# A change to a kernel

A Trainium2 kernel in raw Bass. Each change is traced through the code before it is run; then its result is given, and at the end why.

## The inputs

From the reference program:

~~~python
D_MODEL = 1024
BATCH = 1
SEQ = 1024
DEPTH = 1
DEC_BATCH = 8
DEC_SEQ = 4
PAST_LEN = 1024
PAGE_SIZE = 128
A_HEAD_DIM = 64
A_WIDTH = D_MODEL // 2
A_HEADS = A_WIDTH // A_HEAD_DIM
A_GROUPS = 2
A_HPG = A_HEADS // A_GROUPS
A_STATE = 64
A_CONV = 4
A_CONV_DIM = A_WIDTH + 2 * A_GROUPS * A_STATE
A_CHUNK = 128
B_CH = 16
B_WIDTH = D_MODEL // 2
B_GROUPS = B_WIDTH // B_CH
B_STATE = 64
C_HEAD_DIM = 64
C_WIDTH = D_MODEL // 2
C_HEADS = C_WIDTH // C_HEAD_DIM
C_KV_HEADS = 2
C_GQA = C_HEADS // C_KV_HEADS
C_KV_WIDTH = C_KV_HEADS * C_HEAD_DIM
WINDOW = 128
REL_BUCKETS = 32
REL_MAX_DIST = 128
D_FF = -(-8 * D_MODEL // (3 * 256)) * 256
N_BRANCH = 3
EPS = 1e-6
OFF_Z = 0
OFF_XBC = OFF_Z + A_WIDTH
OFF_DT = OFF_XBC + A_CONV_DIM
OFF_U = OFF_DT + A_HEADS
OFF_Q = OFF_U + B_WIDTH
OFF_K = OFF_Q + C_WIDTH
OFF_V = OFF_K + C_KV_WIDTH
OFF_GATE = OFF_V + C_KV_WIDTH
IN_COLS = OFF_GATE + N_BRANCH * D_MODEL
kernel_name = 'hybrid_ssd_s5_swa_step'
~~~

The reference program's inputs, by name, type and shape:

~~~text
x_prompt: float32 [1, 1024, 1024]
x_sample: float32 [8, 4, 1024]
state_ssd: float32 [1, 8, 8, 64, 64]
state_conv: float32 [1, 8, 3, 768]
state_s5_re: float32 [1, 8, 32, 64]
state_s5_im: float32 [1, 8, 32, 64]
cache_k: float32 [1, 8, 128, 2, 64]
cache_v: float32 [1, 8, 128, 2, 64]
norm1_w: float32 [1, 1024]
w_in: float32 [1, 1024, 5640]
conv_w: float32 [1, 4, 768]
conv_b: float32 [1, 768]
ssd_a_log: float32 [1, 8]
ssd_dt_bias: float32 [1, 8]
ssd_d: float32 [1, 8]
ssd_norm_w: float32 [1, 512]
s5_lam_re: float32 [1, 32, 64]
s5_lam_im: float32 [1, 32, 64]
s5_log_dt: float32 [1, 32]
s5_b_re: float32 [1, 32, 64, 16]
s5_b_im: float32 [1, 32, 64, 16]
s5_c_re: float32 [1, 32, 16, 64]
s5_c_im: float32 [1, 32, 16, 64]
s5_d: float32 [1, 32, 16]
s5_w_glu: float32 [1, 512, 1024]
attn_sinks: float32 [1, 8]
w_br_a: float32 [1, 512, 1024]
w_br_b: float32 [1, 512, 1024]
w_br_c: float32 [1, 512, 1024]
w_out: float32 [1, 1024, 1024]
norm2_w: float32 [1, 1024]
w_ffn_up: float32 [1, 1024, 5632]
w_ffn_down: float32 [1, 2816, 1024]
rel_bias: float32 [32, 8]
final_norm_w: float32 [1024]
~~~

## The kernel

This version passes the check below. Parts that the changes do not touch are left out, as marked.

~~~python
from collections import namedtuple
from contextlib import ExitStack
import math
import numpy as np
import concourse.bass as bass
from concourse import mybir
F32 = mybir.dt.float32
F32R = mybir.dt.float32r
BF16 = mybir.dt.bfloat16
ACT = mybir.ActivationFunctionType
ALU = mybir.AluOpType
AX = mybir.AxisListType
P = 128
D = 1024
SEQ = 1024
NSEQ, DSEQ = 8, 4
SMP = NSEQ * DSEQ
T = SEQ + SMP
KD = D // P
# ... lines 20 to 23 left out
HD = 64
DFF = 2816
# ... lines 26 to 47 left out
def used_columns(u):
    for p, nf in enumerate(FFN_PASSES):
# ... lines 50 to 52 left out
HALF = T // 2
CHUNK = HALF // 2
UP_PAIRS = DFF // P - 1
DOWN_TILES = [4, 6, 6, 6]
PAIRS = UP_PAIRS + 4 * len(DOWN_TILES)
# ... lines 58 to 63 stand in the diff
def order_of(x):
    return LAST_ORDER if x == PAIRS - 1 else ORDER
def done_count(x, product):
    return 7 * x + order_of(x).index(product) + 1
def depth(x):
    return 4 if x < UP_PAIRS else DOWN_TILES[(x - UP_PAIRS) // 4] // 2
# ... lines 70 to 117 left out
def build(nc, io):
# ... lines 119 to 123 left out
    SC = UO + CH
    top = ExitStack()
    ps_all = top.enter_context(nc.psum_tensor("ps", [P, 8, 512], F32))
    acc = [ps_all[:, n, :] for n in range(3)]
    bank = [ps_all[:, n, :] for n in range(8)]
    def sb(stack, name, shape, dt=F32):
        return stack.enter_context(nc.sbuf_tensor(name, shape, dt))
    def sem(name):
        return top.enter_context(nc.semaphore(name))
    HH = sb(top, "HH", [P, KD, T], F32R)
    HL = sb(top, "HL", [P, KD, T], F32R)
    WRAW = sb(top, "WRAW", [P, 2, 1024])
    WH = sb(top, "WH", [P, 2, 1024], F32R)
    WL = sb(top, "WL", [P, 2, 1024], F32R)
    GT = sb(top, "GT", [P, T])
# ... lines 139 to 145 left out
    def prm(name, a=0, n=None):
        at, width = PCOL[name]
        return PRM[:, at + a:at + (width if n is None else a + n)]
    IDENT = prm("ident")
# ... lines 150 to 204 left out
    DTT = sb(pdt, "DTT", [P, 10, 9, 8])
# ... lines 206 to 214 left out
    pd = ExitStack()
# ... lines 216 to 258 left out
    p2.close()
    p5 = ExitStack()
    SOP = sb(p5, "SOP", [P, 12, T], F32R)
    X1 = sb(p5, "X1", [P, KD, T])
    SQ5 = sb(p5, "SQ5", [P, T])
# ... lines 264 to 270 stand in the diff
    sb(p5, "padSTG", [P, 11 * T + 2 * T])
    STG = sb(p5, "STG", [P, STAGE, T], F32R)
    SAB = sb(p5, "SAB", [P, 2, HALF])
    FODD = sb(p5, "FODD", [P, T])
    RB = sb(p5, "RB", [P, 4, HALF])
    p5.close()
    p5 = ExitStack()
    sb(p5, "padFS", [P, 20 * T])
    FS = sb(p5, "FS", [P, 3, 384])
    p5.close()
    def dma_sem(name):
        return sem("dma_" + name)
    Count = namedtuple("Count", "sem base")
    def after(eng, count, value):
        eng.wait_ge(count.sem, count.base + value)
    et_half, vn_half = sem("exp_acum_half"), sem("v_new_half")
    conv_last, yn_ok = sem("conv_last_tap"), sem("y_a_normed")
# ... lines 288 to 294 stand in the diff
    SFN = {}
    def SF(name):
        return SP_[:, SFN.setdefault(name, len(SFN)), :]
    def conv_finish(dve, stt, i):
        dve.wait_ge(th_ok, i + 1)
        stt(PX[:, i, :], TH[:, i % 2, :], 1.0, CV[:, i % 2, :], ALU.add, ALU.mult).then_inc(xbc_ok, 1)
    def softplus_and_cumsum(dve, do, sync, tt, ts, stt):
# ... lines 302 to 305 left out
        do(tt(f(0)[:, 0:8, :], bank[3][:, 0:64].rearrange("p (a b) -> p a b", b=8),
              bc(prm("dt_bias").unsqueeze(1), [P, 8, 8]), ALU.add))
# ... lines 308 to 334 left out
        tt(f(6), f(5), bc(DTT[:, 9, 0, :].unsqueeze(1), [P, 9, 8]), ALU.mult).then_inc(ap_ok, 1)
# ... lines 336 to 338 left out
    pn_root, pn_rc, pn_rs = sem("norm_chunk_root_done"), sem("norm_chunk_rstd"), sem("norm_chunk_rstd_spread")
# ... lines 340 to 362 left out
    s_out = dma_sem("outputs")
# ... lines 364 to 388 left out
    s_x1s, s_x1c = Count(s_hot, 32), [Count(s_par, 16), Count(s_bc, 32), Count(s_ust, 64)]
    s_x1l = [Count(s_ks, 16), Count(s_vc, 16), Count(s_kt, 16)]
    s_wr = [Count(s, 16) for s in s_rawx]
    s_fst, s_fsl = [Count(s_xc[0], 64), Count(s_xc[1], 64), Count(s_xc[2], 128), Count(s_scv, 16)], Count(s_x[7], 32)
    s_fop = [Count(s_x[k], 32) for k in range(7)]
    wt_ok, wh_ok, wl_ok = Count(den_ok, 1), Count(us_ok, 1), Count(ar_ok, 1)
    pd, ar_used, dr = Count(bias_mm, 2), Count(step_ok, 1), Count(sem("quadrant_made"), 0)
    dd, si_ok = Count(den_inv, 1), Count(mag_ok, 1)
# ... lines 397 to 402 stand in the diff
    chain, row_tile = sem("dve_chain"), sem("row_tile_done")
    cn_sq, cn_add = sem("late_square_done"), sem("late_square_added")
    cn_used = sem("chunk_rstd_used")
    uscr = nc.dram_tensor("u_scratch", (512, T), F32, kind="Internal").ap()
# ... lines 407 to 417 left out
    def bc(a, shape):
        return a.broadcast_to(shape)
    def x1_wait(stage):
        def wait(eng, k):
            for n in range(3):
                eng.wait_ge(acc_free[n], TILE0[stage] + k + 1)
        return wait
    NORMS = [
        dict(src=lambda k: X0[:, k, :], hf=HF, weight="norm1"),
        None,
        dict(tiles=6, width=D, src=lambda k: X1[:, k, :], source_ready=x1_wait("out"), sq=[SQ5, GT], acc=AC5,
# ... lines 429 to 434 left out
    def norm_squares_act(q, beside=None):
        m = NORMS[q]
        for k in range(m["tiles"]):
# ... lines 438 to 441 left out
            nc.scalar.activation(m["sq"][k % 2][:], m["src"](k), ACT.Square).then_inc(sq_done, 1)
# ... lines 443 to 446 left out
    def y_square_act(j):
        nc.scalar.wait_ge(ya_ok, j + 1)
        nc.scalar.activation(PX[:, 8:12, y_cols(j)], PX[:, 0:4, y_cols(j)], ACT.Square).then_inc(pq_done, 1)
# ... lines 450 to 461 left out
    def y_roots_act():
        for n in range(3):
            mean = y_spread_at(n)[:, 0:CHUNKS[n][1]]
            nc.scalar.wait_ge(rs_sq, n + 1)
            nc.scalar.activation(mean, mean, ACT.Ln, bias=prm("eps")).then_inc(log_ok, 1)
        for n in range(3):
            mean = y_spread_at(n)[:, 0:CHUNKS[n][1]]
            nc.scalar.wait_ge(log_ok, n + 1)
            nc.scalar.activation(mean, mean, ACT.Exp, scale=-0.5).then_inc(rs_all, 1)
# ... lines 471 to 504 left out
    def x_first_square(eng, k):
        eng.wait_ge(x_loaded(0, k), 16)
        if k % 2 == 0:
            nc.scalar.activation(x_square_at(0, k), X0[:, k, 0:384], ACT.Square).then_inc(pq_done, 1)
# ... lines 509 to 533 left out
                last = nc.tensor.matmul(x_sums_at(0)[:, j:j + 1], x_square_at(0, k)[:, P * j:P * j + P], prm("ones", 0, 1),
                                        start=(k == 1 and j == 0), stop=k == KD - 1, skip_group_check=True)
# ... lines 536 to 543 left out
    def x_root_act(n):
        nc.scalar.wait_ge(pn_sum, n + 1)
        parts = [(P, 3 * n, 3 * n + 3)] if n < 2 else [(P, 6, 8), (SMP, 8, 9)]
        for rows, a, b in parts:
            nc.scalar.activation(RC[0:rows, a:b], x_sums_at(n)[0:rows, a - 3 * n:b - 3 * n], ACT.Sqrt,
                                 bias=prm("eps")[0:rows], scale=1.0 / D).then_inc(pn_root, 1)
# ... lines 550 to 553 left out
        for rows, a, b in parts:
# ... lines 555 to 582 left out
    def x_split_act(i0, i1):
        for i in range(i0, i1):
# ... lines 585 to 587 left out
            nc.scalar.copy(HH[:, k, c0:c0 + w], x_full(i)[:, 0:w]).then_inc(h_hi, 1)
# ... lines 589 to 594 left out
    def chunk_squares_act(q, n):
        m = NORMS[q]
        c0, w = CHUNKS[n]
        t0 = TILE0[m["stage"]]
        for k in LATE:
            nc.scalar.wait_ge(acc_free[n], t0 + k + 1)
            if n == 0:
                nc.scalar.wait_ge(sq_used, SQ_BASE[q] + k - 1)
            nc.scalar.activation(m["sq"][k % 2][:, c0:c0 + w], X1[:, k, c0:c0 + w], ACT.Square).then_inc(cn_sq, 1)
    def chunk_root_act(q, n):
        nc.scalar.wait_ge(pn_sum, 3 * (q - 1) + n + 1)
        parts = [(P, 3 * n, 3 * n + 3)] if n < 2 else [(P, 6, 8), (SMP, 8, 9)]
        for rows, a, b in parts:
            nc.scalar.activation(RC[0:rows, a:b], chunk_sums_at(n, q)[0:rows, a - 3 * n:b - 3 * n], ACT.Sqrt,
                                 bias=prm("eps")[0:rows], scale=1.0 / D).then_inc(pn_root, 1)
    def chunk_add_dve(q, n):
        m, dve = NORMS[q], nc.vector
        c0, w = CHUNKS[n]
        t0 = TILE0[m["stage"]]
        for k in LATE:
            dve.wait_ge(acc_done[n], t0 + k + 1)
# ... lines 616 to 626 left out
    def chunk_recip_dve(q, n):
# ... lines 628 to 630 left out
        for rows, a, b in parts:
            dve.reciprocal(RC[0:rows, a:b], RC[0:rows, a:b]).then_inc(pn_rc, 1)
# ... lines 633 to 639 left out
    def chunk_spread_pe(q, n):
# ... lines 641 to 647 left out
        last.then_inc(pn_rs, 1)
    def pool_low(q, i):
        return q == 2 and i % 3 == 1
    def low_wait(eng, q, i):
        by_pool = sum(pool_low(q, x) for x in range(i + 1))
        eng.wait_ge(h_lo, HF_BASE[q] + i + 1 - by_pool)
        if by_pool:
            eng.wait_ge(h_lo_pool, by_pool)
# ... lines 656 to 664 left out
    def norm_split_dve(q, i0=0, i1=3 * KD):
        m, dve = NORMS[q], nc.vector
        for i in range(i0, i1):
            n, k = divmod(i, KD)
            c0, w = CHUNKS[n]
            dve.wait_ge(pn_rs, 3 + n + 1)
# ... lines 671 to 681 left out
    def norm_split_act(q, beside=None, i0=0, i1=3 * KD):
        m, b = NORMS[q], HF_BASE[q]
        for i in range(i0, i1):
# ... lines 685 to 687 left out
            nc.scalar.copy(HH[:, k, c0:c0 + w], m["src"](k)[:, c0:c0 + w]).then_inc(h_hi, 1)
            if beside is not None:
                beside(i)
    def y_dst(j):
        return PU[:, j, :] if j < 4 else PX[:, j - 4, :]
    ATTN_STEPS = [*range(NBLK), None, *range(NBLK, 2 * NBLK)]
# ... lines 694 to 705 stand in the diff
        if u == FFN:
            flat = RINGB[:].rearrange("p a b -> p (a b)")
            return flat[:, 0:1024], flat[:, 1024:2048]
        if u == FFN + 1:
            return SOP[:, 10, 0:1024], SOP[:, 11, 0:1024]
# ... lines 711 to 713 left out
    def ring(g):
        n = depth(g // 7) * P
        s = g % RING
        both = (WH[:, s, :] if s < 2 else WL[:, s - 2, :] if s < 4 else
                RINGB[:, 2 * s - 8:2 * s - 6, :].rearrange("p a b -> p (a b)"))
        return both[:, 0:n], both[:, 512:512 + n]
# ... lines 720 to 733 left out
    def quad(product):
        return ps_all[:, QUAD[product]:QUAD[product] + 2, 0:CHUNK]
    def by_chunk(a):
        return a.rearrange("p (c w) -> p c w", c=2)
# ... lines 738 to 747 left out
    LOWER, UPPER = slice(0, HALF), slice(HALF, T)
    def moving(x, product, k, c):
        cols = slice(CHUNK * c, CHUNK * c + CHUNK)
        if x >= UP_PAIRS:
            d = (x - UP_PAIRS) // 4
            t = f_tile(F_AT[d][ORDER.index(product)] + k)
            return t[:, LOWER][:, cols], t[:, UPPER][:, cols]
        if product in (5, 6, 7):
            return [a[:, k, cols] for a in s_rows(product - 5)]
        at, half = {1: (0, LOWER), 2: (4, LOWER), 4: (4, UPPER), 3: (0, UPPER)}[product]
        return HH[:, at + k, half][:, cols], HL[:, at + k, half][:, cols]
# ... lines 759 to 772 left out
    def down_quadrant(m, t, n):
        return X1[:, 2 * m + n, (LOWER, UPPER)[t]]
    block = top.enter_context(nc.Block())
    @block.sync
    def _(sp):
        def first_weights(u):
            if u >= 4:
                sp.wait_ge(split_ok, u - 3 if u < 6 else u - 1)
            if u in (2, 3):
                sp.dma_start(WXR[:, u - 2, :], io["w"][u]).then_inc(s_rawx[u - 2], 16)
            else:
                sp.dma_start(WRAW[:, u % 2, :], io["w"][u]).then_inc(s_raw[u % 2], 16)
        def x_chunk(n, ks=range(KD)):
            c0, w = CHUNKS[n]
            for k in ks:
                sp.dma_start(X0[:, k, c0:c0 + w], io["x"][k][:, c0:c0 + w]).then_inc(x_loaded(n, k), 16)
# ... lines 789 to 796 left out
        sp.dma_start(BC[:], io["bc"]).then_inc(s_bc, 16)
        sp.dma_start(S0[:], io["s0"]).then_inc(s_bc, 16)
# ... lines 799 to 878 left out
        sp.wait_ge(s_out, 16 * 8)
        sp.dma_start(KS[:, :, 0:P], io["ks"]).then_inc(s_ks, 16)
        sp.dma_start(VC[:], io["vc"]).then_inc(s_vc, 16)
        weights_of(UNIT0["branch"] + 2, FFN + 2)
        def raw_load(x):
# ... lines 884 to 886 left out
            if x < UP_PAIRS:
# ... lines 888 to 890 left out
                sp.dma_start(dst[:], io["w"][u:u + 2].rearrange("a p n -> p a n")).then_inc(s.sem, 16)
# ... lines 892 to 894 left out
            while left:
# ... lines 896 to 899 left out
                sp.dma_start(dst[:, :, at * P:(at + n) * P],
                             io["w"][u:u + 2].rearrange("a p n -> p a n")[:, :, (f - f0) * P:(f - f0 + n) * P]).then_inc(s.sem, 16)
# ... lines 902 to 904 left out
        for k in range(LATE[0]):
            for n in range(3):
                sp.wait_ge(acc_free[n], TILE0["out"] + k + 1)
            sp.dma_start(xscr[k], X1[:, k, :]).then_inc(s_x1s.sem, 16)
        for n, (c0, w) in enumerate(CHUNKS):
            sp.wait_ge(acc_free[n], TILE0["out"] + KD)
            sp.dma_start(xscr[LATE[0]:KD].rearrange("k p t -> p k t")[:, :, c0:c0 + w],
                         X1[:, LATE[0]:KD, c0:c0 + w]).then_inc(s_x1c[n].sem, 16)
# ... lines 913 to 918 left out
        def x1_load(j):
            sp.dma_start(X1[:, j, :], xscr[j]).then_inc(s_x1l[(0, 1, 1, 2)[j // 2]].sem, 16)
# ... lines 921 to 950 left out
        for x in range(UP_PAIRS, PAIRS):
# ... lines 952 to 973 left out
            if (d, m) == (0, 2):
                after(sp, s_fsl, 16 * 7)
                for i in range(4):
                    f_load(1, i, done_count(UP_PAIRS, ORDER[i]))
# ... lines 978 to 984 left out
                f_load(2, 6, done_count(x, ORDER[4]))
            if (d, m) == (2, 0):
                for i in range(2):
                    f_load(3, i, done_count(x, ORDER[i]))
# ... lines 989 to 1000 stand in the diff
        nc.gpsimd.memset(ZERO[:], 0.0).then_inc(consts_ok, 1)
        pool.wait_ge(consts_ok, 1)
        def split(u, slot, loaded, tiles_done, wd):
            if tiles_done is not None:
                pool.wait_ge(acc_done[2], tiles_done)
            src = io["w"][u] if isinstance(u, int) else io["w"][bass.ds(u, 1)].rearrange("a p n -> (a p) n")
# ... lines 1007 to 1011 left out
        def split_packed(u):
            columns = lambda w: w.rearrange("p (k c) -> p k c", c=P)
            raw, wh = columns(WRAW[:, u % 2, :]), columns(WH[:, u % 2, :])
            pool.wait_ge(acc_done[2], TILE_END[u - 2])
            nc.gpsimd.dma_start(wh[:, :, 0:8], columns(io["w"][u])[:, :, 0:8]).then_inc(s_high[u % 2], 16)
# ... lines 1017 to 1026 left out
        def tt(out, a, b, op=ALU.mult):
            return nc.gpsimd.tensor_tensor(out, a, b, op)
# ... lines 1029 to 1165 left out
        def split_apart(u):
            wh, wl = high_low(u)
# ... lines 1168 to 1181 left out
            nc.gpsimd.tensor_tensor(wl, raw, wh.bitcast(F32), ALU.subtract).then_inc(split_ok, 1)
# ... lines 1183 to 1207 left out
        while u < FFN + 2:
# ... lines 1209 to 1228 left out
            if u == 6:
# ... lines 1230 to 1239 left out
                tt(PICK[:], PICK[:], prm("ident", 96, 8), ALU.add).then_inc(consts_ok, 1)
                nc.gpsimd.tensor_copy(IDB[:], IDENT).then_inc(consts_ok, 1)
                nc.gpsimd.tensor_copy(MASKB[:], prm("mask")).then_inc(consts_ok, 1)
                nc.gpsimd.tensor_copy(MASKSB[:], prm("mask_s")[0:SMP, :]).then_inc(consts_ok, 1)
# ... lines 1244 to 1266 left out
        def low(x, i):
            g, (a, n) = 7 * x + i, WEIGHT_AT[order_of(x)[i]]
            after(pool, wh_ok, g + 1)
            high, lo = ring(g)
            tt(in_tiles(lo), raw_part(x, a, n), in_tiles(high).bitcast(F32), ALU.subtract).then_inc(wl_ok.sem, 1)
        def difference(x, a, b, out, lows, sums):
            after(pool, wl_ok, 7 * x + lows)
            if 4 * x + sums > 0:
                after(pool, wt_ok, 4 * x + sums)
            tt(raw_part(x, *out), raw_part(x, *a), raw_part(x, *b), ALU.subtract).then_inc(wt_ok.sem, 1)
        norm_lows(0, KD)
        for x in range(PAIRS):
# ... lines 1279 to 1281 left out
            difference(x, W22, W12, W12, 1, 1)
            low(x, 1)
            low(x, 2)
            difference(x, W22, W11, W11, 2, 2)
            low(x, 3)
# ... lines 1287 to 1296 stand in the diff
            if apart is None:
                wh, wl = WH[:, slot, k * P:(k + 1) * P], WL[:, slot, k * P:(k + 1) * P]
            else:
                wh, wl = (a[:, k * P:(k + 1) * P] for a in high_low(apart))
            nc.tensor.matmul(out, wh, rl, start=start, stop=False)
            nc.tensor.matmul(out, wl, rh, start=False, stop=False)
            return nc.tensor.matmul(out, wh, rh, start=False, stop=stop)
# ... lines 1304 to 1312 left out
        def tile(no, slot, koff, nk, RH, RL, kbase=0, before=None, chunks=range(3), before_no=None):
# ... lines 1314 to 1331 left out
        def simple_loop(name, pairs, nk, RH, RL, skip=0, kbase=0, before=None):
            u0, t0 = UNIT0[name] + skip, TILE0[name] + skip
# ... lines 1334 to 1336 left out
        def first_unit(name, before, pairs=4, nk=KD, RH=HH, RL=HL):
# ... lines 1338 to 1341 left out
        def last_pair(name, q, nk=KD, RH=HH, RL=HL):
# ... lines 1343 to 1569 left out
        def ssd_chunk(n):
            smp = n == NBLK
            rows = SMP if smp else P
            cols = (lambda a: a[:, SEQ:T]) if smp else (lambda a: blk(a, n))
# ... lines 1574 to 1602 left out
            for g in range(2):
                mask = MASKSB[:] if smp else MASKB[:]
                last = nc.tensor.matmul(bank[5 + g][0:rows, 0:4 * rows], IDB[0:rows, 0:rows],
                                        bc(mask.unsqueeze(1), [rows, 4, rows]), start=False, stop=True,
                                        skip_group_check=True)
# ... lines 1608 to 1626 left out
            for p in range(2):
# ... lines 1628 to 1630 left out
                for h in sorted(heads):
                    m = L[0:rows, h, 0:rows] if not smp else LS[:, 1, h, :]
                    nc.tensor.matmul(y_at(h), XS[0:rows, h * HD:(h + 1) * HD], m, start=p == 0 or smp, stop=smp,
                                     skip_group_check=True)
# ... lines 1635 to 1662 left out
        def scores(p):
# ... lines 1664 to 1679 left out
            lo = P if n == 0 else 0
# ... lines 1681 to 1746 left out
        def pv(p):
# ... lines 1748 to 1751 left out
            if a is None:
# ... lines 1753 to 1759 left out
                for b, kv in pairs:
                    last = nc.tensor.matmul(out(b, kv), VN[:, b * P + 64 * kv:b * P + 64 * kv + 64],
                                            PT[0:DSEQ, 1, at(b, kv):at(b, kv) + 16], start=False, stop=True,
                                            skip_group_check=True)
# ... lines 1764 to 1790 left out
        def bank_free(x, product):
            if x == 0:
                for n, tiles in {1: ((0, 1), (1, 1)), 5: ((2, 1), (0, 2)), 7: ((1, 2), (2, 2))}.get(product, ()):
                    pe.wait_ge(acc_free[n], FFN_TILE + tiles)
                if product == 6:
                    after(pe, ar_used, 1)
                if product == 3:
                    after(pe, dr, 1)
                if product == 4:
                    after(pe, dr, 2)
                if product in (5, 6, 7, 3):
                    after(pe, sl_ok, 4 * {5: 1, 6: 2, 7: 3, 3: 4}[product])
            elif x < UP_PAIRS:
                after(pe, *{1: (ar_used, 2 * x), 6: (ar_used, 2 * x + 1), 5: (dr, 5 * x - 1), 3: (dr, 5 * x + 1),
                             7: (dr, 5 * x), 4: (dr, 5 * x + 2), 2: (dr, 5 * x - 2)}[product])
            else:
                y = 9 * (x - UP_PAIRS)
                if y == 0 and product in (1, 5, 7, 2):
                    after(pe, *{1: (ar_used, 2 * x), 5: (dr, 5 * x - 1), 7: (dr, 5 * x), 2: (dr, 5 * x - 2)}[product])
                else:
                    turn = {1: y - 3, 6: y + 1, 5: y - 1, 3: y + 2, 7: y, 4: y + 3, 2: y - 2}[product]
                    after(pe, dd, turn)
# ... lines 1813 to 1851 stand in the diff
        def out_dma(dst, src):
            act.dma_start(dst, src).then_inc(s_out, 16)
            outs[0] += 1
        def outs_landed():
            act.wait_ge(s_out, 16 * outs[0])
        def evict(no, dst):
            for n, (c0, w) in enumerate(CHUNKS):
                act.wait_ge(acc_done[n], no + 1)
                nc.scalar.copy(dst[:, c0:c0 + w], acc[n][0:dst.shape[0], 0:w]).then_inc(acc_free[n], 1)
# ... lines 1861 to 1863 left out
        def gate(g, chunks=range(3)):
# ... lines 1865 to 1867 left out
            for n in chunks:
                c0, w = CHUNKS[n]
                act.wait_ge(acc_done[n], no + 1)
                nc.scalar.activation(GT[:, c0:c0 + w], acc_of(no, n)[:, 0:w], ACT.Tanh, scale=0.5).then_inc(acc_free[n], 1)
            if 2 in chunks:
                evicted(no)
                act.dma_start(tscr[g], GT[:]).then_inc(s_gst, 16)
        act.dma_start(PRM[:], io["params"]).then_inc(s_par, 16)
        act.dma_start(HOT[:], io["hot"]).then_inc(s_hot, 16)
        act.dma_start(RTAB[:], io["rtab"]).then_inc(s_hot, 16)
# ... lines 1878 to 1880 left out
        nc.scalar.activation(SF("step"), prm("log_dt"), ACT.Exp).then_inc(step_ok, 1)
        act.wait_ge(ar_ok, 1)
        nc.scalar.activation(SF("mag"), SF("ar"), ACT.Exp).then_inc(mag_ok, 1)
        def high_weights(u):
            if u in (2, 3):
                act.wait_ge(s_rawx[u - 2], 16)
                nc.scalar.copy(high_low(u)[0], WXR[:, u - 2, :]).then_inc(first_high, 1)
# ... lines 1888 to 1890 left out
            nc.scalar.copy(high_low(u)[0], WRAW[:, u % 2, :]).then_inc(first_high, 1)
        def high_halves():
            for half in range(2):
                c = slice(512 * half, 512 * half + 512)
                for u in range(2):
                    act.wait_ge(s_raw[u], 16)
                    nc.scalar.copy(WH[:, u, c], WRAW[:, u, c]).then_inc(first_high, 1)
        def bias_rows(half):
            r = 64 * half
            act.wait_ge(bias_mm, half + 1)
            nc.scalar.copy(BT8[r:r + 8, :], bank[2 + half][r:r + 8, 0:BHALF]).then_inc(bias_ev, 1)
# ... lines 1902 to 1937 left out
        def u_sample_copy():
            act.wait_ge(s_uld, 12 * 16)
            nc.scalar.copy(U[P // 2:P, :, 0:UO], U[0:P // 2, :, UO + CH + 1:UC]).then_inc(us_ok, 1)
# ... lines 1941 to 2095 left out
        for n in range(NBLK + 1):
# ... lines 2097 to 2115 left out
            for h in range(8):
                dst = LS[:, 0, h, :] if smp else L[:, h, :]
                last = nc.scalar.activation(dst, bank[5 + h // 4][0:rows, (h % 4) * rows:(h % 4 + 1) * rows], ACT.Exp,
                                            bias=DTT[0:rows, 7, n, h:h + 1])
# ... lines 2120 to 2231 left out
        def x_again(k):
            act.dma_start(X1[:, k, :], io["x"][k]).then_inc(s_x[k], 16)
# ... lines 2234 to 2259 left out
        def weight_high(g):
# ... lines 2261 to 2266 left out
            product = order_of(x)[i]
            if product in (5, 6, 7, 4):
                after(act, wt_ok, 4 * x + {5: 1, 7: 2, 6: 3, 4: 4}[product])
            nc.scalar.copy(in_tiles(ring(g)[0]), raw_part(x, *WEIGHT_AT[product])).then_inc(wh_ok.sem, 1)
# ... lines 2271 to 2274 left out
        def h_sum_high(s):
            if s == 3:
                act.wait_ge(acc_done[2], FFN_TILE + 2)
            for k in range(4):
                after(act, ss_ok, 4 * (0, 2, 1, 3)[s] + k + 1)
                nc.scalar.copy(s_dest(s)[0][:, k, :], s_source(s)[:, k, :]).then_inc(sh_ok.sem, 1)
        def f_high(q, i):
# ... lines 2282 to 2290 left out
            nc.scalar.copy(f_stage(q, i)[0], f_source(i)).then_inc(fh_ok.sem, 1)
# ... lines 2292 to 2304 left out
        for x in range(UP_PAIRS):
# ... lines 2306 to 2314 left out
            nc.scalar.copy(by_chunk(R1), quad(1)).then_inc(ar_used.sem, 1)
# ... lines 2316 to 2327 left out
            nc.scalar.copy(by_chunk(R2), quad(6)).then_inc(ar_used.sem, 1)
# ... lines 2329 to 2333 left out
                f_high(q, 5)
            weight_high(g + 9)
            silu(x, RG, 3)
            if q is not None:
# ... lines 2338 to 2346 stand in the diff
            for i in range(7):
                if 7 * x + i + AHEAD < 7 * PAIRS:
                    weight_high(7 * x + i + AHEAD)
                if i in (2, 4):
                    for e in beside[0:2] if i == 2 else beside[2:]:
                        f_high(10, e)
                if m >= 1 and i == 1:
                    if m >= 2:
# ... lines 2355 to 2386 stand in the diff
        def do(ins):
            ins.then_inc(chain, 1)
            count[0] += 1
        def sync():
            dve.wait_ge(chain, count[0])
        def tt(out, a, b, op=ALU.mult):
            return nc.vector.tensor_tensor(out, a, b, op)
# ... lines 2394 to 2397 left out
        def stt(out, a, s, b, op0=ALU.mult, op1=ALU.mult):
            return nc.vector.scalar_tensor_tensor(out=out, in0=a, scalar=s, in1=b, op0=op0, op1=op1)
# ... lines 2400 to 2420 left out
        nc.vector.reciprocal(SF("den"), SF("den")).then_inc(den_inv, 1)
# ... lines 2422 to 2476 left out
        for b in range(4):
            pr0 = 4 * b
            dve.wait_ge(st_mm, b + 1)
            sums = [ps_all[:, 3:5, 0:3 * SC].rearrange("p i (a c) -> p i a c", a=3),
# ... lines 2481 to 2794 left out
        def add_to_x1(stage, norm=None):
            for k in range(KD if norm is None else LATE[0]):
# ... lines 2797 to 2799 left out
                for n, (c0, w) in enumerate(CHUNKS):
                    dve.wait_ge(acc_done[n], no + 1)
                    tt(X1[:, k, c0:c0 + w], X1[:, k, c0:c0 + w], acc[n][:, 0:w], ALU.add).then_inc(acc_free[n], 1)
# ... lines 2803 to 2820 left out
        def first_product(n):
# ... lines 2822 to 2824 left out
            tt(GT[:, c0:c0 + w], FS[:, n, 0:w], bank[3 + n][:, 0:w]).then_inc(acc_free[n], 1)
# ... lines 2826 to 2831 left out
        def h_sum_low(s):
            if s == 2:
                dve.wait_ge(acc_done[2], FFN_TILE + 2)
            high, lo = s_dest(s)
            for k in range(4):
                after(dve, sh_ok, 4 * s + k + 1)
                tt(lo[:, k, :], s_source(s)[:, k, :], high[:, k, :].bitcast(F32), ALU.subtract).then_inc(sl_ok.sem, 1)
# ... lines 2839 to 2849 left out
        def quadrant(x, out, held, product, turn):
            after(dve, pd, done_count(x, product))
            tt(by_chunk(out), by_chunk(held), quad(product), ALU.add).then_inc(dr.sem, 1)
# ... lines 2853 to 2859 left out
        def f_low(q, i):
            e = 7 * q + i
            after(dve, fh_ok, e + 1)
            high, lo, _ = f_stage(q, i)
            tt(lo, f_source(i), high.bitcast(F32), ALU.subtract).then_inc(fl_ok.sem, 1)
# ... lines 2865 to 2874 left out
        for x in range(UP_PAIRS):
# ... lines 2876 to 2899 left out
            quadrant(x, f[:, LOWER], R2, 3, 3)
            after(dve, dr, 5 * x + 4)
            ffn_product(x, LOWER, RG, 1)
# ... lines 2903 to 2906 left out
            ffn_product(x, UPPER, RV, 2)
        def down_add(x, m, t, n, product, turn=0):
            y = 9 * (x - UP_PAIRS)
            after(dve, pd, done_count(x, product))
            if turn:
# ... lines 2912 to 2932 stand in the diff
            down_add(x, m, 1, 1, 5)
            down_add(x, m, 1, 1, 7, 2)
            down_add(x, m, 0, 1, 6)
            down_add(x, m, 1, 0, 6)
            down_add(x, m, 1, 1, 6, 3)
            if x == UP_PAIRS:
                f_sums(10)
            if x == UP_PAIRS + 1:
                f_low(10, 2)
                f_sum_last(10)
                f_low(10, 3)
# ... lines 2944 to 2955 stand in the diff
                f_low(10, 1)
            down_add(x, m, 0, 1, 3, 4)
            if x == UP_PAIRS + 1:
# ... lines 2959 to 2978 stand in the diff
    import concourse.bacc as _bacc
    from concourse.bass_utils import run_bass_kernel_spmd as _run
    a = {k: _np.asarray(v) for k, v in inputs.items()}
    f32 = _np.float32
    def cols(x):
# ... lines 2984 to 2986 left out
    x = cols({"p": a["x_prompt"][0], "s": a["x_sample"]}).reshape(KD, P, T)
    w_in = a["w_in"][0]
    z0, xbc0, dt0, u0, q0, k0, v0, g0 = 0, 512, 1280, 1288, 1800, 2312, 2440, 2568
# ... lines 2990 to 3060 left out
    ks = a["cache_k"][0].reshape(NSEQ, P, P).transpose(2, 0, 1)
# ... lines 3062 to 3064 left out
    outs = {"y": (KD, P, T), "ssd_p": (P, 4, HD), "conv_p": (P, 6, 3), "conv_s": (P, 6, 24), "s5p": (P, 2, 16),
# ... lines 3066 to 3068 left out
    io, arrays = {}, {}
    for name, v in ins.items():
        arrays["in_" + name] = _np.ascontiguousarray(v, dtype=f32)
        io[name] = nc.dram_tensor("in_" + name, v.shape, F32, kind="ExternalInput").ap()
    for name, shape in outs.items():
        io[name] = nc.dram_tensor("out_" + name, shape, F32, kind="ExternalOutput").ap()
# ... lines 3075 to 3093 left out
~~~

## The check

Each version is built for the chip and then run in the instruction-level simulator with its race detector on. The run must end, and the outputs must be finite and agree with the reference within bounds. A version can fail by a data race, a semaphore race, a deadlock, NaN or inf, wrong values, a read of memory that it has not written, or a refusal by the build. The simulator fills memory that was never written with NaN and refuses most reads of bytes that still belong to an earlier tile.

## Change 1, to the kernel above

~~~diff
--- before.py
+++ after.py
@@ -58,6 +58,8 @@
 ORDER, LAST_ORDER = (1, 5, 7, 6, 2, 3, 4), (1, 5, 7, 6, 4, 3, 2)
 QUAD = {1: 0, 6: 0, 5: 2, 3: 2, 7: 4, 4: 4, 2: 6}
 FRESH = (1, 5, 7, 2)
+LAST_CHUNK = (5, 7, 6, 4, 3, 2)
+TOKENS = 88
 RING = 6
 AHEAD = 4
 STAGE = 4
@@ -264,7 +266,7 @@
     AC5 = sb(p5, "AC5", [P, T])
     RAWB = sb(p5, "RAWB", [P, 2, 1024])
     RINGB = sb(p5, "RINGB", [P, 4, 512], F32R)
-    RC2 = sb(p5, "RC2", [P, 2])
+    RC2 = sb(p5, "RC2", [P, 14])
     p5.close()
     p5 = ExitStack()
     SPREAD = sb(p5, "SPREAD", [P, T])
@@ -288,7 +290,7 @@
     den_ok, den_inv, up_ok, rows_ok = sem("s5_den"), sem("s5_den_inverse"), sem("s5_powers"), sem("s5_rows_ready")
     pool_chain = sem("pool_chain")
     bsscr = nc.dram_tensor("bias_s_scratch", (8, BW_S), F32, kind="Internal").ap()
-    N_OUT_TOTAL = 11 + 2 * KD
+    N_OUT_TOTAL = 11 + 12
     LF = L[0:SMP, :, :].rearrange("p a b -> p (a b)")
     LS = LF[:, 0:512].rearrange("p (i h q) -> p i h q", i=2, h=8)
     BTM = LF[:, 512:1024].rearrange("p (b d) -> p b d", b=4)
@@ -397,6 +399,7 @@
     ss_ok, sh_ok, sl_ok = Count(hf_done, 48), Count(h_hi, 48), Count(h_lo, 40)
     fm_ok, fs_ok, fh_ok, fl_ok = Count(sem("ffn_ready"), 0), Count(sem("ffn_sum"), 0), Count(sin_ok, 1), Count(w_ok, 1)
     fsq, fad, fsum, froot, frc = Count(sq_done, 6), Count(sq_used, 6), Count(pn_sum, 6), Count(pn_root, 8), Count(pn_rc, 8)
+    fspr = Count(pn_rs, 6)
     y_ok, yp_ok, sc_ok = sem("y_final"), sem("y_final_by_pool"), sem("spread_copied")
     h_lo_pool = sem("h_low_by_pool")
     log_ok, rs_all = sem("ssd_log_done"), sem("ssd_rstd_spread")
@@ -694,12 +697,30 @@
     NSTEP = len(ATTN_STEPS)
     def branch_at(p):
         return p - 1 if p >= 1 else None
-    BY_POOL = (0, 1)
-    def row_done(eng, i, k):
-        if k in BY_POOL:
-            eng.wait_ge(yp_ok, 2 * i + k + 1)
+    BY_POOL = (0, 1, 2)
+    LAST = PAIRS - 1
+    GROUPS = 4
+    def group_cols(g):
+        t0 = (HALF, 0)[g % 2] + CHUNK * (g // 2)
+        return slice(t0, t0 + CHUNK)
+    def group_bank(g):
+        return bank[QUAD[(1, 7)[g % 2]] + g // 2]
+    def group_sums(g):
+        return group_bank(g)[0:TOKENS, 496:499]
+    def group_roots(g):
+        return RC2[0:TOKENS, 3 * g:3 * g + 3]
+    def last_part(c, product):
+        return 7 * LAST + 1 + 6 * c + LAST_CHUNK.index(product) + 1
+    def last_add(c, n):
+        return 9 * (LAST - UP_PAIRS) + 1 + 8 * c + n
+    OUT_ROWS = [(0, 3), (3, 6), (6, 8)]
+    def rows_done(eng, g, k0, k1):
+        if k1 <= len(BY_POOL):
+            eng.wait_ge(yp_ok, 3 * g + k1)
         else:
-            eng.wait_ge(y_ok, 6 * i + k - 1)
+            eng.wait_ge(y_ok, 5 * g + k1 - 3)
+    def group_out(g, k0, k1):
+        return io["y"][k0:k1, :, group_cols(g)].rearrange("k p t -> p k t"), X1[:, k0:k1, group_cols(g)]
     def acc_of(no, n):
         return bank[3 + n] if no in (TILE0["up0"] + 1, TILE0["out"] + 7) else acc[n]
     def high_low(u):
@@ -989,12 +1010,11 @@
             if (d, m) == (2, 3):
                 f_load(3, 5, done_count(x, ORDER[3]))
                 f_load(3, 6, done_count(x, ORDER[4]))
-        for k in (2, 0, 3, 4, 1, 5, 6, 7):
-            row_done(sp, 0, k)
-            sp.dma_start(io["y"][k][:, UPPER], X1[:, k, UPPER]).then_inc(s_out, 16)
-        for k in (2, 4, 0, 6):
-            row_done(sp, 1, k)
-            sp.dma_start(io["y"][k][:, LOWER], X1[:, k, LOWER]).then_inc(s_out, 16)
+        for g in range(GROUPS):
+            for rows in OUT_ROWS:
+                if (g, rows) != (GROUPS - 1, OUT_ROWS[0]):
+                    rows_done(sp, g, *rows)
+                    sp.dma_start(*group_out(g, *rows)).then_inc(s_out, 16)
         sp.wait_ge(s_out, 16 * N_OUT_TOTAL)
     @block.gpsimd
     def _(pool):
@@ -1287,10 +1307,11 @@
             difference(x, W21, W11, W11, 4, 3)
             for i in range(4, 7):
                 low(x, i)
-        for i, half in enumerate((UPPER, LOWER)):
-            pool.wait_ge(sc_ok, i + 1)
+        for g in range(GROUPS):
+            pool.wait_ge(sc_ok, g + 1)
             for k in BY_POOL:
-                tt(X1[:, k, half], X1[:, k, half], SPREAD[:, half]).then_inc(yp_ok, 1)
+                row = X1[:, k, group_cols(g)]
+                tt(row, row, SPREAD[:, group_cols(g)]).then_inc(yp_ok, 1)
     @block.tensor
     def _(pe):
         def mm3(out, k, slot, rh, rl, start, stop, apart=None):
@@ -1813,39 +1834,64 @@
                 if (x - UP_PAIRS) % 4 == 0:
                     d = (x - UP_PAIRS) // 4
                     after(pe, s_fop[ORDER.index(product)], 8 * sum(DOWN_TILES[:d + 1]))
+        def product_chunk(x, i, c):
+            product, nk = order_of(x)[i], depth(x)
+            high, lo = ring(7 * x + i)
+            out = quad(product)[:, c, :]
+            for k in range(nk):
+                mh, ml = moving(x, product, k, c)
+                wh, wl = high[:, k * P:(k + 1) * P], lo[:, k * P:(k + 1) * P]
+                nc.tensor.matmul(out, wh, ml, start=product in FRESH and k == 0, stop=False, skip_group_check=True)
+                nc.tensor.matmul(out, wl, mh, start=False, stop=False, skip_group_check=True)
+                last = nc.tensor.matmul(out, wh, mh, start=False, stop=k == nk - 1, skip_group_check=True)
+            return last
         def strassen_product(x, i):
-            product, nk, g = order_of(x)[i], depth(x), 7 * x + i
-            bank_free(x, product)
-            after(pe, wl_ok, g + 1)
-            high, lo = ring(g)
-            for c in range(2):
-                out = quad(product)[:, c, :]
-                for k in range(nk):
-                    mh, ml = moving(x, product, k, c)
-                    wh, wl = high[:, k * P:(k + 1) * P], lo[:, k * P:(k + 1) * P]
-                    nc.tensor.matmul(out, wh, ml, start=product in FRESH and k == 0, stop=False, skip_group_check=True)
-                    nc.tensor.matmul(out, wl, mh, start=False, stop=False, skip_group_check=True)
-                    last = nc.tensor.matmul(out, wh, mh, start=False, stop=k == nk - 1, skip_group_check=True)
-            last.then_inc(pd.sem, 1)
-        for x in range(PAIRS - 1):
+            bank_free(x, order_of(x)[i])
+            after(pe, wl_ok, 7 * x + i + 1)
+            product_chunk(x, i, 0)
+            product_chunk(x, i, 1).then_inc(pd.sem, 1)
+        def last_product(c, product):
+            i = order_of(LAST).index(product)
+            if c == 0 and product in (5, 7, 2):
+                bank_free(LAST, product)
+            if c == 0 and product == 6:
+                after(pe, dd, last_add(0, 0))
+            if product in (4, 3):
+                after(pe, dd, last_add(c, {4: 2, 3: 1}[product]))
+            if c == 0:
+                after(pe, wl_ok, 7 * LAST + i + 1)
+            product_chunk(LAST, i, c).then_inc(pd.sem, 1)
+        def final_sums(g):
+            after(pe, fad, 7 + 2 * g)
+            t0 = group_cols(g).start
+            for b in range(3):
+                last = nc.tensor.matmul(group_sums(g)[:, b:b + 1], AC5[:, t0 + TOKENS * b:t0 + TOKENS * (b + 1)], prm("ones", 0, 1),
+                                        start=True, stop=True, skip_group_check=True)
+            last.then_inc(fsum.sem, 1)
+        def final_spread(g):
+            after(pe, frc, g + 1)
+            for b in range(3):
+                last = nc.tensor.matmul(group_bank(g)[:, TOKENS * b:TOKENS * (b + 1)], bc(group_roots(g)[:, b:b + 1], [TOKENS, P]),
+                                        IDENT[0:TOKENS, 0:TOKENS], start=True, stop=True, skip_group_check=True)
+            last.then_inc(fspr.sem, 1)
+        for x in range(LAST):
             for i in range(7):
                 strassen_product(x, i)
-        def final_sum(product, half, squares, start, stop):
-            for c in range(2):
-                last = nc.tensor.matmul(quad(product)[:, c, :], prm("ones"), by_chunk(squares[:, half])[:, c, :], start=start,
-                                        stop=stop, skip_group_check=True)
-            return last
-        for i in range(6):
-            strassen_product(PAIRS - 1, i)
-        after(pe, dd, 9 * (PAIRS - UP_PAIRS - 1) + 5)
-        after(pe, fad, 7)
-        final_sum(1, UPPER, AC5, True, True).then_inc(fsum.sem, 1)
-        strassen_product(PAIRS - 1, 6)
-        after(pe, dd, 9 * (PAIRS - UP_PAIRS - 1) + 7)
-        after(pe, fad, 8)
-        final_sum(7, LOWER, AC5, True, False)
-        after(pe, fsq, 10)
-        final_sum(7, LOWER, SQ5, False, True).then_inc(fsum.sem, 1)
+        strassen_product(LAST, 0)
+        for product in LAST_CHUNK:
+            last_product(0, product)
+        final_sums(0)
+        last_product(1, 5)
+        final_spread(0)
+        final_sums(1)
+        last_product(1, 7)
+        final_spread(1)
+        for product in LAST_CHUNK[2:]:
+            last_product(1, product)
+        final_sums(2)
+        final_spread(2)
+        final_sums(3)
+        final_spread(3)
     @block.scalar
     def _(act):
         outs = [0]
@@ -2338,9 +2384,9 @@
                 f_high(q, 6)
             weight_high(g + 10)
         silu(UP_PAIRS - 1, RV, 5)
-        def final_square(k, half, out, adds):
+        def final_square(k, cols, out, adds):
             after(act, dd, adds)
-            nc.scalar.activation(out[:, half], X1[:, k, half], ACT.Square).then_inc(fsq.sem, 1)
+            nc.scalar.activation(out[:, cols], X1[:, k, cols], ACT.Square).then_inc(fsq.sem, 1)
         for x in range(UP_PAIRS, PAIRS):
             beside = {UP_PAIRS: (0, 1), UP_PAIRS + 1: (2, 3, 4, 5, 6)}.get(x, ())
             y, m = 9 * (x - UP_PAIRS), x - (PAIRS - 4)
@@ -2355,32 +2401,35 @@
                         after(act, fad, (1, 3)[m - 2])
                     final_square(2 * m - 2, slice(0, T), SQ5, y)
                     final_square(2 * m - 1, slice(0, T), GT, y)
-                if m == 1 and i == 4:
-                    for k in BY_POOL:
+                if m in (1, 2) and i == 4:
+                    for k in ((0, 1), (2,))[m - 1]:
                         nc.scalar.mul(X1[:, k, :], X1[:, k, :], prm("normf", k, 1))
                 if m == 3 and i == 4:
                     nc.scalar.activation(RC2[:, 0:1], ZERO[:], ACT.Sqrt)
-        y = 9 * (PAIRS - UP_PAIRS - 1)
+        def final_root(g):
+            after(act, fsum, g + 1)
+            nc.scalar.activation(group_roots(g), group_sums(g), ACT.Sqrt, bias=prm("eps")[0:TOKENS], scale=1.0 / D).then_inc(froot.sem, 1)
+        def spread_copy(g):
+            after(act, fspr, g + 1)
+            nc.scalar.copy(SPREAD[:, group_cols(g)], group_bank(g)[:, 0:CHUNK]).then_inc(sc_ok, 1)
         after(act, fad, 5)
-        final_square(7, UPPER, GT, y + 6)
-        final_square(6, UPPER, SQ5, y + 7)
-        def final_root(i):
-            after(act, fsum, i + 1)
-            sums = quad((1, 7)[i])
-            nc.scalar.activation(sums, sums, ACT.Sqrt, bias=prm("eps"), scale=1.0 / D).then_inc(froot.sem, 1)
-        def spread_copy(i):
-            after(act, frc, i + 1)
-            nc.scalar.copy(by_chunk(SPREAD[:, (UPPER, LOWER)[i]]), quad((1, 7)[i])).then_inc(sc_ok, 1)
-        final_square(7, LOWER, GT, y + 8)
-        final_root(0)
-        spread_copy(0)
-        final_square(6, LOWER, SQ5, y + 9)
-        final_root(1)
-        spread_copy(1)
-        for k in (3, 1, 5, 7):
-            row_done(act, 1, k)
-            out_dma(io["y"][k][:, LOWER], X1[:, k, LOWER])
-        assert outs[0] + KD + KD // 2 == N_OUT_TOTAL
+        for c in range(2):
+            u, l = group_cols(2 * c), group_cols(2 * c + 1)
+            final_square(7, u, GT, last_add(c, 3))
+            final_square(6, u, SQ5, last_add(c, 6))
+            final_square(7, l, GT, last_add(c, 7))
+            final_square(6, l, SQ5, last_add(c, 8))
+            final_root(2 * c)
+            if c == 0:
+                spread_copy(0)
+                final_root(1)
+                spread_copy(1)
+        spread_copy(2)
+        final_root(3)
+        spread_copy(3)
+        rows_done(act, GROUPS - 1, *OUT_ROWS[0])
+        out_dma(*group_out(GROUPS - 1, *OUT_ROWS[0]))
+        assert outs[0] + 11 == N_OUT_TOTAL
     @block.vector
     def _(dve):
         count = [0]
@@ -2912,21 +2961,32 @@
                 after(dve, dd, y + turn)
             a = by_chunk(down_quadrant(m, t, n))
             tt(a, a, quad(product), ALU.add).then_inc(dd.sem, 1)
-        def square_sum(half, squares, turn):
+        def square_sum(cols, squares, turn):
             after(dve, fsq, turn)
-            tt(AC5[:, half], AC5[:, half], squares[:, half], ALU.add).then_inc(fad.sem, 1)
-        def final_recip(i):
-            after(dve, froot, i + 1)
-            sums = quad((1, 7)[i])
-            dve.reciprocal(sums, sums).then_inc(frc.sem, 1)
-        def final_rows(i, ks):
-            dve.wait_ge(sc_ok, i + 1)
-            half = (UPPER, LOWER)[i]
+            tt(AC5[:, cols], AC5[:, cols], squares[:, cols], ALU.add).then_inc(fad.sem, 1)
+        def last_down_add(c, product, t, n, turn=0):
+            after(dve, pd, last_part(c, product))
+            if turn:
+                after(dve, dd, last_add(c, turn))
+            a = down_quadrant(3, t, n)[:, CHUNK * c:CHUNK * c + CHUNK]
+            tt(a, a, quad(product)[:, c, :], ALU.add).then_inc(dd.sem, 1)
+        def group_square_sum(g, k):
+            n = 6 + 2 * g + (k == 6)
+            if k == 6:
+                after(dve, fad, n - 1)
+            square_sum(group_cols(g), (SQ5, GT)[k - 6], n + 1)
+        def final_recip(g):
+            after(dve, froot, g + 1)
+            dve.reciprocal(group_roots(g), group_roots(g)).then_inc(frc.sem, 1)
+        def final_rows(g, ks):
+            dve.wait_ge(sc_ok, g + 1)
             for k in ks:
-                row = by_chunk(X1[:, k, half])
-                stt(row, row, prm("normf", k, 1), quad((1, 7)[i]), ALU.mult, ALU.mult).then_inc(y_ok, 1)
+                row = X1[:, k, group_cols(g)]
+                stt(row, row, prm("normf", k, 1), group_bank(g)[:, 0:CHUNK], ALU.mult, ALU.mult).then_inc(y_ok, 1)
         for x in range(UP_PAIRS, PAIRS):
             d, m = divmod(x - UP_PAIRS, 4)
+            if x == LAST:
+                break
             if d == 0:
                 after(dve, s_x1l[(0, 1, 1, 2)[m]], (32, 64, 64, 32)[m])
             down_add(x, m, 0, 0, 1)
@@ -2944,12 +3004,10 @@
             if d == 3 and m == 1:
                 after(dve, fsq, 2)
                 tt(AC5[:], SQ5[:], GT[:], ALU.add).then_inc(fad.sem, 1)
-            if d == 3 and m >= 2:
+            if d == 3 and m == 2:
                 for j in range(2):
-                    after(dve, fad, 2 * m - 3 + j)
-                    square_sum(slice(0, T), (SQ5, GT)[j], 2 * m - 1 + j)
-            if x == PAIRS - 1:
-                break
+                    after(dve, fad, 1 + j)
+                    square_sum(slice(0, T), (SQ5, GT)[j], 3 + j)
             down_add(x, m, 0, 0, 2, 1)
             if x == UP_PAIRS:
                 f_low(10, 0)
@@ -2959,20 +3017,50 @@
                 for i in range(4, 7):
                     f_low(10, i)
             down_add(x, m, 1, 0, 4, 5)
+        down_add(LAST, 3, 0, 0, 1)
+        after(dve, fad, 3)
+        square_sum(slice(0, T), SQ5, 5)
+        last_down_add(0, 5, 1, 1)
+        after(dve, fad, 4)
+        square_sum(slice(0, T), GT, 6)
+        last_down_add(0, 7, 1, 1, 1)
+        last_down_add(0, 6, 1, 1, 2)
+        last_down_add(0, 6, 1, 0)
+        last_down_add(0, 6, 0, 1)
         after(dve, fad, 5)
-        square_sum(UPPER, GT, 7)
-        down_add(x, m, 1, 0, 4, 5)
-        after(dve, fad, 6)
-        square_sum(UPPER, SQ5, 8)
-        down_add(x, m, 0, 1, 3, 4)
-        square_sum(LOWER, GT, 9)
+        group_square_sum(0, 7)
+        last_down_add(0, 4, 1, 0, 4)
+        last_down_add(0, 3, 0, 1, 5)
+        group_square_sum(0, 6)
+        last_down_add(0, 2, 0, 0, 0)
+        group_square_sum(1, 7)
+        group_square_sum(1, 6)
         final_recip(0)
-        final_rows(0, (2,))
-        down_add(x, m, 0, 0, 2, 1)
-        final_rows(0, (3, 4, 5, 6))
+        last_down_add(1, 5, 1, 1)
+        final_rows(0, (3, 4))
         final_recip(1)
-        final_rows(0, (7,))
-        final_rows(1, range(2, KD))
+        final_rows(0, (5,))
+        last_down_add(1, 7, 1, 1, 1)
+        final_rows(0, (6, 7))
+        final_rows(1, (3, 4))
+        last_down_add(1, 6, 1, 1, 2)
+        last_down_add(1, 6, 1, 0)
+        last_down_add(1, 6, 0, 1)
+        group_square_sum(2, 7)
+        last_down_add(1, 4, 1, 0, 4)
+        final_rows(1, (5,))
+        group_square_sum(2, 6)
+        last_down_add(1, 3, 0, 1, 5)
+        final_rows(1, (6,))
+        group_square_sum(3, 7)
+        last_down_add(1, 2, 0, 0)
+        final_rows(1, (7,))
+        group_square_sum(3, 6)
+        final_recip(2)
+        final_rows(2, (3, 4))
+        final_recip(3)
+        final_rows(2, (5, 6, 7))
+        final_rows(3, range(3, KD))
     top.close()
 def kernel(**inputs):
     import numpy as _np
~~~

### Trace

1. Hunks in order.
   - Constants: `LAST_CHUNK` and `TOKENS = 88` are new.
   - `RC2` grows from 2 to 14 columns.
   - `N_OUT_TOTAL` becomes 23.
   - `fspr = Count(pn_rs, 6)` is new.
   - Helpers: groups of 264 columns, group banks, roots in `RC2`, `BY_POOL` widened to rows 0-2, and `rows_done`.
   - SP: y leaves in 11 DMAs. Pool: four groups of three rows.
   - PE: the last pair is split by chunk, with `final_sums` and `final_spread`.
   - ACT: row 2 is premultiplied, and squares, roots and copies go per group.
   - DVE: the last pair is written out by hand.

2. Sizes. T = 1056, HALF = 528, CHUNK = 264 = 3*88. UP_PAIRS = 21, PAIRS = 37, LAST = 36. Groups 0..3 start at columns 528, 0, 792 and 264, and together cover 0..1055 once. `group_bank` gives banks 0, 4, 1, 5. Sums lie in columns 496:499 of a 512-wide bank. Roots reach `RC2` column 11 of 14.

3. Do the `pd` counts agree? Product 1 gives 7*36+1 = 253. `last_part(0, 5)` is 252+1+0+0+1 = 254, `last_part(0, 2)` is 259, `last_part(1, 5)` is 260 and `last_part(1, 2)` is 265. PE issues 5, 7, 6, 4, 3, 2 for c = 0 and the same order for c = 1, with one increment each. They agree. The six ring slots hold g = 253..258 for the last six products, and no later g exists (7*37 = 259), so chunk 1 can reread its weights. Slot 258 % 6 was last used by g = 252, product 1, which finishes both chunks first.

4. `dd` counts. The base is 9*15 = 135 and product 1's add makes 136 = `last_add(0, 0)`. Then 5:137, 7:138, 6 into (1,1):139, 6 into (1,0):140, 6 into (0,1):141, 4:142, 3:143, 2:144. Chunk 1 gives 145..152. The turns fit: 7 waits for 137, 6 for 138, 4 for 140, 3 for 141. Product 2 passes turn 0, so it does not wait for `dd` at all, and its operand X1[:,6,LOWER] was written at 136. Is that read unordered? DVE already waited for 137 in `last_down_add(0, 7, 1, 1, 1)`, so it closes.

5. PE against DVE on the banks. Product 6 c = 0 accumulates onto product 1 in bank 0 after 136. Product 4 waits for `last_add(c, 2)` (7 has been read), and product 3 for `last_add(c, 1)` (5 has been read). For c = 1, products 5, 7 and 2 use banks 3, 5 and 7. Their previous users were the full-width adds of pair 35, and c = 0's `bank_free` waited for those. Product 6 c = 1 in bank 1 needs 136, which was waited for at c = 0. No gap appears.

6. Does a `start=True` of `final_sums` destroy an open accumulation? The Trainium skill's PSUM page says such a matmul clears the bits of its whole bank in the written quadrants. `final_sums(0)` hits bank 0 after fad 7. Fad 7 needs fsq 8, whose square waited for dd 142, past all product-6 reads of bank 0 (141). `final_sums(1)` hits bank 4 after fad 9, hence dd 144, and product 4's read was 142. Sums 2 in bank 1 need fad 11, hence dd 150, past 149. Sums 3 in bank 5 need fad 13, hence 152. Nothing accumulates in those banks afterwards.

7. `fad` and `fsq` by hand. Before LAST, fad = 3. Summing SQ5 (fsq 5) gives 4 and GT (fsq 6) gives 5. ACT waits for fad 5 before overwriting either buffer. ACT squares: (7,u) at 139 is fsq 7, (6,u) at 142 is 8, (7,l) at 143 is 9, (6,l) at 144 is 10, then 11..14 at 147, 150, 151 and 152. `group_square_sum(g, k)` waits for fsq 7+2g+(k==6): 7, 8, 9, 10 and so on. The k = 6 sum also waits for the k = 7 one through fad n-1 = 6, 8, 10, 12. The last value is 13 = 7+2*3. Square columns are disjoint between groups.

8. Deadlock?
   - PE: sums 0, (1,5), spread 0 (frc 1), sums 1 (fad 9), (1,7), spread 1 (frc 2), the rest.
   - DVE: fad 7, then 144, fad 8, fad 9, recip 0 (froot 1), add (1,5), rows 0, recip 1, add (1,7).
   - ACT: four squares, root 0, copy 0, root 1, copy 1.
   - Root 0 needs only sums 0. Recip 0 frees spread 0, since PE's (1,5) needs nothing from DVE. Copy 0 frees rows 0. Sums 1 already has fad 9, and root 1 leads to recip 1 and spread 1.
   - Chunk 1: PE's product 4 waits for 146, which DVE issues before needing product 6. Squares at 147, 150, 151 and 152 each follow adds placed before the DVE sum that uses them. Tail: root 2, recip 2, spread 2, copy 2, root 3, recip 3, spread 3, copy 3.
   - No cycle.

9. `final_spread` operands. The stationary operand is `bc(group_roots(g)[:, b:b+1], [TOKENS, P])`, 88 partitions by 128 columns. The moving operand is IDENT[0:88, 0:88]. The result at [m, n] is root[n], so it is the row broadcast wanted. `final_sums` has K = 128, M = 88, N = 1 with fp32 on both sides. The roots are SBUF tiles, written by ACT, inverted by DVE and awaited through frc. ACT's warm-up write of RC2[:, 0:1] comes before ACT's squares of group 0, and root 0 waits for those squares through `fsq`, `fad` and `fsum`. The base 6 of `pn_rs`: `norm_split_dve` waits for 3+n+1, so two norms give six.

10. Same-bank access between engines. ACT's root read of bank 0 precedes recip, spread and copy, and DVE rows wait for sc_ok. PE's chunk-1 products meanwhile write banks 3, 5, 1 and 7. Closed for all four groups.

11. Rows. DVE `y_ok` order: group 0 rows 3, 4, 5, 6, 7 give 1..5, group 1 gives 6..10, group 2 11..15, group 3 16..20. `rows_done` asks 5g+3 for rows 3-5 and 5g+5 for rows 6-7, which match. Pool counts 3g+3. Row 2 is squared at m = 2, i = 1 and premultiplied at m = 2, i = 4, and DVE no longer multiplies it. Pool reads SPREAD and X1 only, no PSUM. Every final row write, by Pool or DVE, follows sc_ok, which follows the squares.

12. Outputs. SP issues 11 and ACT one. The old assertion had outs[0] = 27-12 = 15, of which 4 were y. Now 11+1 = 12, and 12+11 = 23. The DMA shapes are both [P, k, 264].

13. SPREAD starts at p5's base, so it lies over SOP[:, 0, :]. Chunk-1 products now still read pass-3 f tiles while `spread_copy(0)` writes, whereas formerly only product 2 remained. Does a remaining product read SOP row 0? `f_tile` and `F_AT` are left out. The visible load waits (d = 3 tile 5 behind product ORDER[3], tile 6 behind ORDER[4]) fit a ring of 28 tiles where pass 3 starts at tile 0 with product 1. If SOP is first in that ring, row 0 belongs to product 1, which is finished at 253 before any copy. If HH is first, row 0 would fall to product 3. The printed lines do not decide this and show no conflict.

14. Space: `RC2` adds 48 bytes per partition. The full total cannot be formed.

15. Weighing. All counts, banks and waits close. The riskiest printed access is `final_sums` clearing a live bank, closed by `after(pe, fad, 7 + 2 * g)` through the dd waits of the squares. The remaining exposure is SPREAD over SOP row 0 during chunk 1, with the mapping unprinted. The forecast is a pass, with a data race as the alternative.

Verdict before the run: it passes the check (chance of passing: 77 in 100).

### Result

The version passed the check. It also gave the right result on a Trainium2 chip.

## Why change 1 passed

A near version deadlocked:

~~~text
DeadlockException: Deadlock detected!
simulate(): machine quiescent with 60 timeline(s) still parked — deadlock:
  core 0 I-14401: parked on SemWait { wait: SyncWait { sync_type: semaphore, id: 145, ant_name: Some("square_added"), wait_mode: sem_ge_imm, wait_value: Some(17), wait_reg: None }, receive_overhead_ns: 29 }
  core 0 I-17276: parked on SemWait { wait: SyncWait { sync_type: semaphore, id: 105, ant_name: Some("s5_den_inverse"), wait_mode: sem_ge_imm, wait_value: Some(148), wait_reg: None }, receive_overhead_ns: 8 }
[cut]
~~~

From that version to this one:

~~~diff
--- before.py
+++ after.py
@@ -2419,6 +2419,4 @@
             final_square(6, u, SQ5, last_add(c, 6))
             final_square(7, l, GT, last_add(c, 7))
-            if c == 1:
-                spread_copy(1)
             final_square(6, l, SQ5, last_add(c, 8))
             final_root(2 * c)
@@ -2426,4 +2424,5 @@
                 spread_copy(0)
                 final_root(1)
+                spread_copy(1)
         spread_copy(2)
         final_root(3)
~~~

The tight place is copy 1 on ACT against DVE's `final_rows(1, (3, 4))`. That call opens with `dve.wait_ge(sc_ok, g + 1)`, here `sc_ok` at 2, and stands before all chunk-1 adds of product 6. ACT's first chunk-1 square, `final_square(7, u, GT, last_add(c, 3))`, waits for `last_add(1, 3)` = 135+1+8+3 = 147, the first of those adds. Copy 1 must therefore precede that square. Here it does: `spread_copy(1)` stands under `if c == 0:` after `final_root(1)`, and its input needs only frc 2 and spread 1, which PE issues before chunk-1 product 6.

The near version ran copy 1 in the c = 1 trip, after the squares at 147, 150 and 151. DVE waited for `sc_ok` 2, ACT for dd 147, and neither could move. The message shows it: `s5_den_inverse` at 148 is the base 1 of `Count(den_inv, 1)` plus 147. `square_added` at 17 is likely `fad` 11 with base 6, which is PE in `final_sums(2)`, a bystander. The message names no engine and the parked DVE wait is not in the printed part, so the pairing is read from the code. The rule comes from the code: each engine takes its own stream in order, so a wait may not stand ahead of the increment that another engine needs to satisfy it.

The trace in hindsight. The forecast was right. Step 8 decided it: it lists ACT as "root 0, copy 0, root 1, copy 1" before the chunk-1 squares and finds no cycle. It is thin at the critical link: it never sets `final_rows(1, (3, 4))` and its `sc_ok` 2 against the square at 147. Step 13 rested on the left-out `F_AT` and `f_tile`, and its ring of 28 tiles is a guess; the pass shows no race of SPREAD with SOP row 0 on this run. Step 14 left the space total open, and the build settles it.

To carry over. When a tail is split into groups spread over several engines, write each engine's waits in stream order and check that every copy one engine needs early is issued before the producer's first wait on that engine's later work.
